# A change to a kernel

A Trainium2 kernel in raw Bass. Each change is traced through the code before it is run; then its result is given, and at the end why.

## The inputs

From the reference program:

~~~python
D_MODEL = 1024
BATCH = 1
SEQ = 512
DEPTH = 1
MEM_LEN = 256
HEAD_DIM = 64
NSA_HEADS = 16
NSA_KV_GROUPS = 4
NSA_HPG = NSA_HEADS // NSA_KV_GROUPS
CMP_LEN = 32
CMP_STRIDE = 16
CMP_HIDDEN = 256
SEL_BLOCK = 64
SEL_TOPK = 8
WINDOW = 512
Q_BLOCK = 128
ROPE_THETA = 500000.0
ROPE_DIM = HEAD_DIM // 4
RNN_WIDTH = D_MODEL
RNN_BLOCKS = 16
RNN_BLOCK_DIM = RNN_WIDTH // RNN_BLOCKS
CONV_WIDTH = 4
RGLRU_C = 8.0
XATTN_HEADS = 4
XATTN_WIDTH = XATTN_HEADS * HEAD_DIM
D_FF = 4 * D_MODEL
N_BRANCHES = 3
RMS_EPS = 1e-6
NSA_Q = NSA_HEADS * HEAD_DIM
NSA_KV = NSA_KV_GROUPS * HEAD_DIM
NSA_GATES = NSA_HEADS * 3
IN_WIDTHS = (NSA_Q, NSA_KV, NSA_KV, NSA_KV, NSA_KV, NSA_KV, NSA_KV, NSA_GATES,
             RNN_WIDTH, RNN_WIDTH, XATTN_WIDTH, N_BRANCHES * D_MODEL)
D_IN = sum(IN_WIDTHS)
DEPTH_2 = 2
SSM_WIDTH = 512
SSM_GROUP = 16
SSM_GROUPS = SSM_WIDTH // SSM_GROUP
SSM_STATE = 64
LOG_DT_MIN = math.log(1e-3)
LOG_DT_MAX = math.log(1e-1)
ATTN_HEADS = 8
D_FF_2 = 2816
def setup_inputs(seed=0):
    out = dict(first_inputs(seed))
    for name, value in second_inputs(seed + 1).items():
        if name != "x":
            out[name + "_2"] = value
    return out
def setup_inputs(seed=0):
    import zlib
    import numpy as np
    out = dict(_drawn_inputs(seed))
    spreads = {}
    factors = {'g_mix': 7.248,
     'cmp_pos_k': 8.0,
     'cmp_pos_v': 28.111,
     'b_rg_a': 8.0,
     'b_rg_i': 8.0,
     'g_mem': 8.0,
     'g_mlp': 2.957,
     'g_final': 2.69,
     'mod_b_2': 2.959,
     'norm_pre_2': 4.381,
     'norm_post_2': 5.799,
     'ssm_a_re_2': 64.0,
     'ssm_a_im_2': 12.371,
     'ssm_log_dt_2': 17.417,
     'ssm_b_re_2': 22.168,
     'ssm_b_im_2': 27.854,
     'ssm_c_re_2': 24.095,
     'ssm_c_im_2': 24.708}
    for name, (base, spread) in spreads.items():
        noise = np.random.default_rng([zlib.crc32(name.encode()), seed]).standard_normal(out[name].shape)
        drawn = base * np.exp(spread * noise) if base else spread * noise
        out[name] = __import__('jax').numpy.asarray(drawn.astype(out[name].dtype))
    for name, factor in factors.items():
        out[name] = (out[name] * factor).astype(out[name].dtype)
    return out
~~~

## The kernel

This version passes the check below. Parts that the changes do not touch are left out, as marked.

~~~python
import math
from contextlib import ExitStack
import numpy as np
import concourse.bass as bass
from concourse import mybir
F32 = mybir.dt.float32
F32R = mybir.dt.float32r
BF16 = mybir.dt.bfloat16
ALU = mybir.AluOpType
ACT = mybir.ActivationFunctionType
AX = mybir.AxisListType
NEG = -1e30
EPS = 1e-6
SC = 0.125
NH = 16
NCMP = 31
CF = {}
CB = {}
PR = {}
def _cols(table, items):
    at = 0
    for name, n in items:
        table[name] = (at, n)
# ... lines 24 to 30 stand in the diff
                 ("ssm_d", 8), ("fb", 2), ("are", 64), ("aim", 64), ("ldt", 64), ("pos_k", 16), ("pos_v", 16)])
class Eng:
    def __init__(self, handle, sem):
        self.h, self.sem, self.n, self.q, self.seen, self.gate = handle, sem, 0, [], {}, []
    def need(self, waits):
        out = []
        for sem, v in list(flat(waits)) + self.gate:
            if v > self.seen.get(id(sem), 0):
                self.seen[id(sem)] = v
                out.append((sem, v))
        self.gate = []
        return out
    def do(self, waits, fn, sig=True):
        self.q.append((self.need(waits), fn, self.sem if sig else None, 1))
        if sig:
            self.n += 1
        return (self.sem, self.n)
    def now(self):
        return (self.sem, self.n)
    def run(self, eng):
        for waits, fn, sem, k in self.q:
            for s, v in waits:
                eng.wait_ge(s, v)
            ins = fn()
            if sem is not None:
                ins.then_inc(sem, k)
# ... lines 57 to 67 left out
    def take(self):
        return self.free_list.pop(0)
    def give(self, tile, toks):
        self.free_list.append((tile, toks))
def program(nc, A, out):
    ctx = ExitStack()
    with ctx:
        def sb(name, shape, dt=F32):
            return ctx.enter_context(nc.sbuf_tensor(name, shape, dt))
        def sem(name):
            return ctx.enter_context(nc.semaphore(name))
        pe = Eng(nc.tensor, sem("s_pe"))
        act = Eng(nc.scalar, sem("s_act"))
        dve = Eng(nc.vector, sem("s_dve"))
        pool = Eng(nc.gpsimd, sem("s_pool"))
        sp = Eng(nc.sync, sem("s_sp"))
        comp = [pe, act, dve, pool]
# ... lines 85 to 88 left out
        XH = sb("XH", [128, 8, 512], F32R)
        XL = sb("XL", [128, 8, 512], F32R)
# ... lines 91 to 94 left out
        macc = sb("macc", [128, 768])
        modc = [sb(f"modc{i}", [128, 24]) for i in range(6)]
        NT = 7
# ... lines 98 to 104 stand in the diff
        BIG = sb("BIG", [128, 16384])
        banks = [ctx.enter_context(nc.psum_tensor(f"pb{i}", [128, 512], F32)) for i in range(8)]
        W = Ring([(t, [sem(f"sw{i}"), 0]) for i, t in enumerate(wslots)])
        M = Ring([(t, [sem(f"sm{i}"), 0]) for i, t in enumerate(mslots)])
        T = Ring(tmps)
        P = Ring(whl)
        B = Ring(banks)
        s_ld = [sem("s_ld"), 0]
        s_x = [sem("s_x"), 0]
        s_m = [sem("s_m"), 0]
        s_c = [sem("s_c"), 0]
        s_out = [sem("s_out"), 0]
        def c(name, a=0, b=None, rows=128):
            o, n = CF[name]
            return cf[0:rows, o + a:o + (n if b is None else b)]
# ... lines 120 to 122 left out
        def p(name, i=0, n=1, rows=128):
            o, _ = PR[name]
            return pr[0:rows, o + i:o + i + n]
# ... lines 126 to 131 stand in the diff
            while len(later) > keep:
                later.pop(0)()
        def sync_all():
            run_later()
            toks = [e.now() for e in comp if e.n]
# ... lines 137 to 139 left out
        def load(src, n):
            (t, box), waits = W.take()
            tok = dma(waits, box, t[:, 0:n], src)
            return (t, box), tok
        def tt(e, waits, o, a, b, op):
            return e.do(waits, lambda: e.h.tensor_tensor(o, a, b, op))
        def ts(e, waits, o, a, s1, s2, op0, op1=None):
            if op1 is None:
                return e.do(waits, lambda: e.h.tensor_scalar(o, a, s1, None, op0))
            return e.do(waits, lambda: e.h.tensor_scalar(o, a, s1, s2, op0, op1))
        def stt(waits, o, a, s, b, op0, op1):
            return dve.do(waits, lambda: nc.vector.scalar_tensor_tensor(out=o, in0=a, scalar=s, in1=b, op0=op0, op1=op1))
        def actf(waits, o, a, f, **kw):
            return act.do(waits, lambda: nc.scalar.activation(o, a, f, **kw))
        def red(waits, o, a, op):
            return dve.do(waits, lambda: nc.vector.tensor_reduce(o, a, AX.X, op))
        def cpy(waits, o, a):
            return dve.do(waits, lambda: nc.vector.tensor_copy(o, a))
        def rcp(waits, o, a):
            return dve.do(waits, lambda: nc.vector.reciprocal(o, a))
        def mm(waits, o, l, r, start, stop, sig=False):
            return pe.do(waits, lambda: nc.tensor.matmul(o, l, r, start=start, stop=stop), sig)
# ... lines 162 to 174 stand in the diff
            (h, l), w = P.take()
            a = actf([tok, w], h[:, 0:n], slot[0][:, 0:n], ACT.Copy)
# ... lines 177 to 180 left out
        def gemm(src, kts, widths, rhs, waits, done, n=512, nxt=None):
            split = isinstance(rhs, tuple)
            at = 0
            cur = None
            if split:
                cur = ready.pop() if ready else prep(src(0), kts * widths[0])
            for g, w in enumerate(widths):
                if split:
                    (hi, lo), tok = cur
                    if g + 1 < len(widths):
                        cur = prep(src(g + 1), kts * widths[g + 1])
                    elif nxt is not None:
                        ready.append(prep(*nxt))
                else:
                    slot, tok = load(src(g), kts * w)
                for j in range(0, w, 128):
                    m = min(128, w - j)
                    bank, bw = B.take()
                    for k in range(kts):
                        cs = slice(k * w + j, k * w + j + m)
                        fin = k == kts - 1
                        wk = [tok, bw, waits[k] if isinstance(waits, list) and len(waits) == kts else waits]
                        if split:
                            mm(wk, bank[0:m, 0:n], hi[:, cs], rhs[0](k), k == 0, False)
                            mm(None, bank[0:m, 0:n], hi[:, cs], rhs[1](k), False, False)
                            last = mm(None, bank[0:m, 0:n], lo[:, cs], rhs[0](k), False, fin, fin)
                        else:
                            last = mm(wk, bank[0:m, 0:n], slot[0][:, cs], rhs(k), k == 0, fin, fin)
                    n_old = len(later)
                    B.give(bank, done(at, bank, last))
                    run_later(len(later) - n_old)
                    at += 1
                    tick()
                if split:
                    P.give((hi, lo), [last])
                else:
                    W.give(slot, [last])
        def gemm_tok(src, w, waits, done, lhs=None, nt=4, kts=8, nxt=None):
# ... lines 219 to 225 left out
            for t in range(nt):
                bank, bw = B.take()
                for k in range(kts):
                    cs = slice(k * w, (k + 1) * w)
                    fin = k == kts - 1
                    if split:
                        mm([tok, bw, waits], bank[:, 0:w], lhs[0](k, t), hi[:, cs], k == 0, False)
                        mm(None, bank[:, 0:w], lhs[0](k, t), lo[:, cs], False, False)
                        last = mm(None, bank[:, 0:w], lhs[1](k, t), hi[:, cs], False, fin, fin)
                    else:
                        last = mm([tok, bw, waits], bank[:, 0:w], lhs(k, t), slot[0][:, cs], k == 0, fin, fin)
# ... lines 237 to 244 left out
        def cut(waits, hi, lo, x, e=None, free=None):
            a = actf([waits, free], hi, x, ACT.Copy)
            return [tt(e or dve, [a], lo, x, hi.bitcast(F32), ALU.subtract)]
        def square(src, k, wait, n):
            t, tw = T.take()
            sq = actf([tw, wait], t[:, 0:n], src(k), ACT.Square)
# ... lines 251 to 255 left out
        def rms(src, waits, n=512, sums=None):
            if sums is None:
                bank, bw = B.take()
                for k in range(8):
                    w = waits[k] if isinstance(waits, list) and len(waits) == 8 else waits
# ... lines 261 to 311 left out
        background[0] = mod_all()
# ... lines 313 to 317 left out
        def log1p_exp_neg_abs(waits, o, x, rows, n, u1, u2, u3):
            a = actf(waits, u1, x, ACT.Abs)
# ... lines 320 to 336 left out
        def big(at, *shape):
            n = int(np.prod(shape))
            v = BIG[:, at:at + n]
            if len(shape) == 2:
                return v.rearrange("p (a b) -> p a b", a=shape[0])
            return v
        qT = big(0, 8, 512)
        ksd = big(4096, 4, 512)
        kwd = big(6144, 4, 512)
        V = big(8192, 4, 512)
# ... lines 347 to 349 left out
        kcT = big(14336 + 256, 124)
        Vc = big(14336 + 384, 4, 64)
# ... lines 352 to 357 stand in the diff
        r = rms(lambda k: hT[:, k, :], None)
        def norm_cut(r, g):
# ... lines 360 to 367 left out
        tu = norm_cut(r, "g_mix")
        U = (lambda k: XH[:, k, :], lambda k: XL[:, k, :])
# ... lines 370 to 372 left out
        gemm_tok(A["w_v"][0], 256, tu, v_done(0), Ut, nxt=(A["w_v"][1], 2048))
        gemm_tok(A["w_v"][1], 256, tu, v_done(1), Ut, nxt=(A["w_g"], 384))
# ... lines 375 to 383 stand in the diff
                t1, w1 = T.take()
                x1 = tt(pool, [a, w1], t1[:, 0:n], t0[:, 0:n], C, ALU.mult)
                x2 = tt(dve, [m, x1], t0[:, 0:n], b2[:, 0:n], S, ALU.mult)
                B.give(b2, [x2])
                end = write(t1[:, 0:n], t0[:, 0:n], [x1, x2])
                T.give(t0, end)
                T.give(t1, end)
            later.append(turn)
            return [a]
        def k_done(j, bank, tok):
            dst = (ksd, kwd)[j // 2]
            def write(a, b, w):
# ... lines 396 to 403 left out
        def c_done(j, bank, tok):
            dst = kvd[j // 2]
# ... lines 406 to 411 left out
            return e
        gemm(lambda g: A["w_c"][g], 8, [256] * 2, U, tu, c_done, nxt=(A["w_q"][0], 2048))
# ... lines 414 to 424 stand in the diff
            tok = [x[1] for x in sl]
            bp, bpw = B.take()
            pc = newcols(2)
# ... lines 428 to 432 left out
            for m in range(2):
                bank, bw = B.take()
                for k in range(16):
                    src = kvd[kv][:, :, 2 * k:2 * k + 16 * 30 + 1:16]
                    last = mm([tok, bw], bank[:, 0:124].rearrange("p (g n) -> p g n", g=4),
                              w1[m][:, k, :], src, k == 0, k == 15, k == 15)
                a = actf([last, pbt], hcmp[kv][:, m, :], bank[:, 0:124], ACT.Gelu_apprx_tanh,
                         bias=pc[:, m:m + 1])
# ... lines 441 to 445 left out
        bank, bw = B.take()
# ... lines 447 to 452 left out
        bank, bw = B.take()
# ... lines 454 to 461 left out
        def stat():
            stc[0] = (stc[0] + 1) % 4
            return stc[0]
        def unit(i, branches, dst, extra=None, first_wait=None, cross=False):
            sts = []
            ps = []
            pts = []
            for (ql, kr, w, masked, pad, vf, gc) in branches:
                bank, bw = B.take()
                if masked:
                    mm([bw, first_wait], bank[:, 0:w], ql, kr, True, False)
                    s = mm(None, bank[:, w - 128:w], cbf("ident"), cbf("causal"), False, True, True)
                else:
                    s = mm([bw, first_wait], bank[:, 0:w], ql, kr, True, True, True)
                sts.append([bank, s])
            yield
            k4 = stat()
            base = st[:, 16 * k4:16 * k4 + 16]
# ... lines 480 to 515 stand in the diff
                bank, bw = B.take()
                for kb in range(w // 128):
# ... lines 518 to 520 left out
                t2, tw = T.take()
# ... lines 522 to 542 left out
                T.give(t2, [last])
            a = actf([last], d, o, ACT.Copy)
# ... lines 545 to 555 stand in the diff
                if len(flight) > 1:
                    for _ in flight.pop(0):
                        pass
                next(u)
                flight.append(u)
                tick()
            while drain and flight:
                next(flight[-1], None)
                for _ in flight.pop(0):
# ... lines 565 to 570 stand in the diff
            for j in (0, 2, 1, 3):
                h = 4 * g + j
                b0 = 64 * (h % 2)
                s = mm([bw, s if j == 1 else None], bank[:, j * 31:(j + 1) * 31],
# ... lines 575 to 581 stand in the diff
            a = red([s, st_free[k4]], base[:, 0:4], bv, ALU.max)
# ... lines 583 to 620 stand in the diff
        for x in XP:
            dve.do(None, lambda x=x: nc.vector.memset(x[:, 0:3], 0.0))
# ... lines 623 to 671 left out
        toks = sync_all()
        memT = big(4096, 8, 256)
        kx = big(6144, 2, 256)
        Vx = big(6656, 2, 256)
        qx = big(7168, 2, 512)
# ... lines 677 to 685 stand in the diff
        def kx_done(j, bank, tok):
            return [actf([tok], kx[:, j, :], bank[:, 0:256], ACT.Copy)]
# ... lines 688 to 692 left out
        us = []
        for h in range(4):
            for i in range(4):
                b0 = 64 * (h % 2)
                br = [(qx[b0:b0 + 64, h // 2, i * 128:(i + 1) * 128], kx[b0:b0 + 64, h // 2, :], 256, False, False,
# ... lines 698 to 722 left out
        tw = [cut([ym[k], pe.now()], XH[:, k, :], XL[:, k, :], yrnn[:, k, :], pool) for k in range(8)]
# ... lines 724 to 730 left out
        tu = norm_cut(r, "g_mlp")
        HU = (lambda k: HH[:, k, :], lambda k: HL[:, k, :])
        for q in range(4):
# ... lines 734 to 745 left out
            gemm(lambda g: A["w_dn"][q, g], 8, [256] * 4, HU, [th[k] for k in range(8)], add_h,
                 nxt=(A["w_up"][4 * q + 4], 2048) if q < 3 else (A["f_in"][0, 0], 2048))
# ... lines 748 to 790 left out
        def summer():
            sums = []
            def add_sq(j, tok):
# ... lines 794 to 800 left out
                later.append(go)
# ... lines 802 to 807 stand in the diff
            for q, nk in enumerate((8, 8, 6)):
# ... lines 809 to 831 left out
                gemm(lambda g: A["f_in"][i, 8 * q + g], 8, [256] * nk, U, tu, gu_done,
                     nxt=(A["f_out"][i, 0][:, 2048 * q:2048 * q + 256 * nk], 256 * nk))
                nx = (A["f_in"][i, 8 * q + 8], 2048) if q < 2 else after
                gemm(lambda g: A["f_out"][i, g][:, 2048 * q:2048 * q + 256 * nk], nk, [256] * 4, HU,
# ... lines 836 to 847 stand in the diff
            P2 = float(np.float32(2 * math.pi - P1))
# ... lines 849 to 910 stand in the diff
            KI = ki.unsqueeze(2).to_broadcast([128, 32, 16])
# ... lines 912 to 934 left out
            T.give(t2, [y])
# ... lines 936 to 942 stand in the diff
            gy = us
            ya = big(4096, 8, 512)
# ... lines 945 to 970 stand in the diff
            v16 = lambda t: t[:, 0:128].rearrange("p (a b) -> p a b", a=8)
            made, drawn, outs = {}, {}, {}
            yb_ = {}
            def outer(g):
                co, si = tabs[g % 3]
# ... lines 976 to 984 left out
                v = tt(pool, None, v16(si), A_s, B_c, ALU.mult)
                x = tt(pool, [x, y], co[:, 0:128], co[:, 0:128], u1, ALU.subtract)
# ... lines 987 to 1003 stand in the diff
                b1, bw1 = B.take()
                m1 = mm([tU, tb, bw1], b1[:, :], BA1[r0:r0 + 32, i, :], us[r0:r0 + 32, ft, :], True, True, True)
# ... lines 1006 to 1008 left out
            def states(g):
                co, si = tabs[g % 3]
                b1, m1, b2, m2 = drawn.pop(g)
                (wa, wa_w), (wc, wc_w), (wd, wd_w) = Wt.take(), Wt.take(), Wt.take()
                x1 = tt(dve, [m1, made[g], wa_w], wa, b1[:, :], co, ALU.mult)
# ... lines 1014 to 1024 stand in the diff
                ft, r0, e_ = g // 8, 32 * ((g % 8) // 2), g % 2
                wa, wc, wd, p1, p2 = outs.pop(g)
# ... lines 1027 to 1035 left out
                if g % 8 == 7:
                    t, w = T.take()
                    x = stt([m, w], t[:, :], us[:, ft, :], p("ssm_d", 4 * l + ft), ybank[:, :], ALU.mult, ALU.add)
                    B.give(ybank, [x])
                    x = actf([x], gy[:, ft, :], t[:, :], ACT.Gelu_apprx_tanh)
# ... lines 1041 to 1056 stand in the diff
            read(31)
            tg = act.now()
# ... lines 1059 to 1073 left out
            toks = sync_all()
            qA = big(8192, 8, 512)
            kA = big(12288, 8, 512)
            Vt = big(2048, 4, 512)
# ... lines 1078 to 1087 stand in the diff
            f1, w1 = T.take()
            f2, w2 = T.take()
            f3, w3 = T.take()
# ... lines 1091 to 1094 left out
            a = log1p_exp_neg_abs([dve.now(), w1, w2, w3, w4], f4[0:8, :], fx[0:8, :], 8, 512, f1[0:8, :], f2[0:8, :],
                                  f3[0:8, :])
# ... lines 1097 to 1111 stand in the diff
            gemm_tok(A["m_v"][l, 0], 256, tu, vt_done(0), Ut, nxt=(A["m_v"][l, 1], 2048))
            gemm_tok(A["m_v"][l, 1], 256, tu, vt_done(1), Ut)
            sync_all()
            us_ = []
            for i in range(4):
                for h in range(8):
                    b0 = 64 * (h % 2)
                    w = 128 * (i + 1)
                    br = [(qA[0:66, h, i * 128:(i + 1) * 128], kA[0:66, h, 0:w], w, True, False,
# ... lines 1121 to 1152 left out
                return [a]
            tw = [cut([tm[k], pe.now()], XH[:, k, :], XL[:, k, :], mg[:, k, :], pool) for k in range(8)]
# ... lines 1155 to 1161 stand in the diff
            ffn(l, 1, 2, (A["f_in"][2, 0], 2048) if l == 0 else None)
        while background[0] is not None:
# ... lines 1164 to 1168 left out
        def _(eng):
            sp.run(eng)
        @block.tensor
        def _(eng):
            pe.run(eng)
        @block.vector
        def _(eng):
            dve.run(eng)
        @block.scalar
        def _(eng):
            act.run(eng)
        @block.gpsimd
        def _(eng):
            pool.run(eng)
def _consts():
    cf = np.zeros((128, NCF), np.float32)
    def put(name, v):
        o, n = CF[name]
        cf[:, o:o + n] = v
# ... lines 1188 to 1191 left out
    def rope(pos):
        ang = (pos.astype(np.float32)[:, None] * inv[None, :]).astype(np.float32)
        C = np.ones((128, len(pos)), np.float32)
        S = np.zeros((128, len(pos)), np.float32)
        for b in (0, 64):
            for hh in (0, 8):
                C[b + hh:b + hh + 8] = np.cos(ang.astype(np.float64)).T
                S[b + hh:b + hh + 8] = np.sin(ang.astype(np.float64)).T
        return C, S
    C, S = rope(np.arange(512))
    put("ropeC", C)
    put("ropeS", S)
    C, S = rope(np.arange(NCMP) * 16 + 31)
    put("cmpC", np.tile(C, (1, 4)))
    put("cmpS", np.tile(S, (1, 4)))
    R = np.zeros((128, 128), np.float32)
    for b in (0, 64):
        for m in range(8):
            R[b + m + 8, b + m] = -1.0
# ... lines 1211 to 1217 stand in the diff
    cb[:, o:o + n] = np.eye(128)
    o, n = CB["causal"]
# ... lines 1220 to 1222 left out
    end = np.arange(NCMP) * 16 + 31
# ... lines 1224 to 1234 left out
def _layout(I):
# ... lines 1236 to 1239 left out
    def put(name, v, i=0):
        o, _ = PR[name]
        pr[0:v.shape[0], o + i:o + i + v.shape[1]] = v
# ... lines 1243 to 1301 left out
    S = lambda fn: np.stack([fn(l) for l in range(2)])
# ... lines 1303 to 1320 left out
        cc = [f(n)[l].transpose(2, 0, 1).reshape(64, 512) for n in ("ssm_c_re_2", "ssm_c_im_2")]
# ... lines 1322 to 1326 left out
def kernel(**inputs):
# ... lines 1328 to 1331 left out
    A = {k: nc.dram_tensor(f"in_{k}", v.shape, mybir.dt.from_np(v.dtype), kind="ExternalInput").ap()
# ... lines 1333 to 1338 left out
~~~

## The check

Each version is built for the chip and then run in the instruction-level simulator with its race detector on. The run must end, and the outputs must be finite and agree with the reference within bounds. A version can fail by a data race, a semaphore race, a deadlock, NaN or inf, wrong values, a read of memory that it has not written, or a refusal by the build. The simulator fills memory that was never written with NaN and refuses most reads of bytes that still belong to an earlier tile.

## Change 1, to the kernel above

~~~diff
--- before.py
+++ after.py
@@ -24,7 +24,7 @@
         at += n
     return at
 NCF = _cols(CF, [("ident", 128), ("ropeC", 512), ("ropeS", 512), ("rot", 128), ("cmpC", 124), ("cmpS", 124),
-                 ("padmax", 4), ("cnt", 4), ("mean", 128), ("one", 1)])
+                 ("padmax", 4), ("padscale", 4), ("cnt", 4), ("mean", 128), ("one", 1)])
 NCB = _cols(CB, [("ident", 128), ("causal", 128), ("cmask", 4 * 124)])
 NPR = _cols(PR, [("g_mix", 8), ("g_mlp", 8), ("g_final", 8), ("g_mem", 8), ("conv_w", 32), ("conv_b", 8),
                  ("b_a", 8), ("b_i", 8), ("lam", 8), ("mod_b", 144), ("npre", 48), ("npost", 48), ("c", 8),
@@ -98,7 +98,7 @@
         tmps = [sb(f"tmp{i}", [128, 512]) for i in range(NT)]
         rst = sb("rst", [128, 512])
         cols = sb("cols", [128, 400])
-        st = sb("st", [128, 64])
+        st = sb("st", [128, 80])
         with nc.sbuf_tensor("HH", [128, 8, 512], F32R) as HH, nc.sbuf_tensor("HL", [128, 8, 512], F32R) as HL, \
                 nc.sbuf_tensor("YT", [128, 8, 512], F32) as YT:
             pass
@@ -126,6 +126,10 @@
         def dma(waits, box, dst, src):
             box[1] += 16
             sp.q.append((sp.need(waits), lambda: nc.sync.dma_start(dst, src), box[0], 16))
+            return (box[0], box[1])
+        def adma(waits, box, dst, src):
+            box[1] += 16
+            act.q.append((act.need(waits), lambda: nc.scalar.dma_start(dst, src), box[0], 16))
             return (box[0], box[1])
         later = []
         def run_later(keep=0):
@@ -162,13 +166,12 @@
         def tp(waits, o, i, idn, sig=False):
             return pe.do(waits, lambda: nc.tensor.transpose(o, i, idn), sig)
         background = [None]
-        def tick(n=1):
-            for _ in range(n):
-                if background[0] is not None:
-                    try:
-                        next(background[0])
-                    except StopIteration:
-                        background[0] = None
+        jobs = []
+        def tick():
+            if background[0] is not None and next(background[0], 1) == 1:
+                background[0] = None
+            if jobs and next(jobs[0], 1) == 1:
+                jobs.pop(0)
         ready = []
         def prep(src, n):
             slot, tok = load(src, n)
@@ -352,6 +355,8 @@
         gate = big(14336 + 640, 4, 48)
         hcmp = [big(14336 + 832, 2, 124), big(14336 + 1080, 2, 124)]
         w2s = [big(14336 + 1328, 2, 128), big(14336 + 1584, 2, 64)]
+        dma(None, s_ld, w2s[0][:, :, :], A["cmp_k2"].rearrange("p (a b) -> p a b", a=2))
+        t_w2 = dma(None, s_ld, w2s[1][:, :, :], A["cmp_v2"].rearrange("p (a b) -> p a b", a=2))
         PcTs = [big(14336 + 832 + 512 * i, 512) for i in range(2)]
         PcS = big(14336 + 1856, 124)
         XP = [big(4096 + 516 * i, 516) for i in range(2)]
@@ -375,9 +380,9 @@
         def g_done(t, bank, tok):
             return [actf([tok], gate[:, t, :], bank[:, 0:48], ACT.Sigmoid)]
         gemm_tok(A["w_g"], 48, tu, g_done, Ut, nxt=(A["w_k"][0], 2048))
-        def rope(bank, tok, C, S, n, write):
+        def rope(bank, tok, C, S, n, write, scale=1.0):
             t0, w0 = T.take()
-            a = actf([tok, w0], t0[:, 0:n], bank[:, 0:n], ACT.Copy)
+            a = actf([tok, w0], t0[:, 0:n], bank[:, 0:n], ACT.Copy, scale=scale)
             def turn():
                 b2, bw = B.take()
                 m = mm([a, bw], b2[:, 0:n], c("rot"), t0[:, 0:n], True, True, True)
@@ -414,11 +419,9 @@
         def q_done(j, bank, tok):
             def write(a, b, w):
                 return [tt(dve, w, qT[:, j, :], a, b, ALU.add)]
-            return rope(bank, tok, c("ropeC"), c("ropeS"), 512, write)
+            return rope(bank, tok, c("ropeC"), c("ropeS"), 512, write, SC)
         gemm(lambda g: A["w_q"][g], 8, [256] * 4, U, tu, q_done)
         sync_all()
-        t_w2 = dma([e.now() for e in comp], s_ld, w2s[0][:, :, :], A["cmp_k2"].rearrange("p (a b) -> p a b", a=2))
-        t_w2 = dma(None, s_ld, w2s[1][:, :, :], A["cmp_v2"].rearrange("p (a b) -> p a b", a=2))
         for kv in range(2):
             sl = [load(A["cmp_1"][kv, m], 2048) for m in range(2)]
             w1 = [x[0][0][:, :].rearrange("p (k n) -> p k n", k=16) for x in sl]
@@ -480,36 +483,32 @@
             nb = len(branches)
             for j, (ql, kr, w, masked, pad, vf, gc) in enumerate(branches):
                 bank, s = sts[j]
-                mx = dve.do([s, st_free[k4]], lambda j=j, bank=bank, w=w:
-                            nc.vector.tensor_reduce(base[:, j:j + 1], bank[:, 0:w], AX.X, ALU.max))
+                nm = dve.do([s, st_free[k4]], lambda j=j, bank=bank, w=w: nc.vector.tensor_reduce(
+                    base[:, j:j + 1], bank[:, 0:w], AX.X, ALU.max, negate=True))
                 if pad:
-                    nm = ts(dve, [mx], base[:, 2 + j:3 + j], base[:, j:j + 1], c("padmax", i, i + 1), -SC,
-                            ALU.max, ALU.mult)
-                else:
-                    nm = ts(dve, [mx], base[:, 2 + j:3 + j], base[:, j:j + 1], -SC, None, ALU.mult)
+                    nm = ts(dve, [nm], base[:, j:j + 1], base[:, j:j + 1], c("padmax", i, i + 1), None, ALU.min)
                 t, tw = T.take()
-                e = actf([nm, tw], t[:, 0:w], bank[:, 0:w], ACT.Exp, bias=base[:, 2 + j:3 + j], scale=SC,
+                e = actf([nm, tw], t[:, 0:w], bank[:, 0:w], ACT.Exp, bias=base[:, j:j + 1],
                          accum_out=base[:, 4 + j:5 + j])
                 B.give(bank, [e])
                 if pad:
-                    a = actf([nm], base[:, 6:7], base[:, 2 + j:3 + j], ACT.Exp)
-                    a = ts(dve, [a], base[:, 7:8], base[:, 6:7], 3e38, c("cnt", i, i + 1), ALU.min, ALU.mult)
-                    e2 = tt(dve, [a, e], base[:, 4 + j:5 + j], base[:, 4 + j:5 + j], base[:, 7:8], ALU.add)
+                    a = actf([nm], base[:, 6:7], base[:, j:j + 1], ACT.Exp, scale=c("padscale", i, i + 1))
+                    e2 = stt([a, e], base[:, 4 + j:5 + j], base[:, 6:7], c("cnt", i, i + 1),
+                             base[:, 4 + j:5 + j], ALU.mult, ALU.add)
                 else:
                     e2 = e
                 ps.append((t, w, e2))
-            a = ts(dve, [x[2] for x in ps], base[:, 8:8 + nb], base[:, 4:4 + nb], 1e-30, None, ALU.max)
-            a = rcp([a], base[:, 10:10 + nb], base[:, 8:8 + nb])
+            a = rcp([x[2] for x in ps], base[:, 10:10 + nb], base[:, 4:4 + nb])
+            f = base[:, 12:12 + nb]
             if branches[0][6] is not None:
-                a = tt(dve, [a], base[:, 12:12 + nb], base[:, 10:10 + nb], branches[0][6], ALU.mult)
-                f = base[:, 12:12 + nb]
+                a = stt([a], f, base[:, 10:10 + nb], 1e30, branches[0][6], ALU.min, ALU.mult)
             else:
-                f = base[:, 10:10 + nb]
+                a = ts(dve, [a], f, base[:, 10:10 + nb], 1e30, None, ALU.min)
             sc = []
             for j in range(nb):
                 t, w, e2 = ps[j]
-                sc.append(ts(dve, [a], t[:, 0:w], t[:, 0:w], f[:, j:j + 1], None, ALU.mult))
-            st_free[k4] = [sc[-1]]
+                sc.append(ts(pool if j == 1 else dve, [a], t[:, 0:w], t[:, 0:w], f[:, j:j + 1], None, ALU.mult))
+            st_free[k4] = list(sc)
             yield
             for j in range(nb):
                 t, w, _ = ps[j]
@@ -545,11 +544,13 @@
             B.give(bank, [a])
             if extra is not None:
                 pct_use[extra[3]] = last
-        st_free = [[] for _ in range(4)]
+        st_free = [[] for _ in range(5)]
         flight = []
         def pipeline(units, drain=True):
             for u in units:
                 u = u()
+                if u is None:
+                    continue
                 next(u)
                 if len(flight) > 0:
                     next(flight[-1])
@@ -565,6 +566,7 @@
                     pass
         pct_free = [[]]
         pct_use = {}
+        pct_tok = {}
         def cmp_unit(g, i, PcT, before):
             bank, bw = B.take()
             s = None
@@ -575,7 +577,7 @@
                        qT[b0:b0 + 64, h // 2, i * 128:(i + 1) * 128], kcT[b0:b0 + 64, g * 31:(g + 1) * 31],
                        j == 0, False, j == 2)
             s = mm(None, bank[:, 0:124], cbf("ident"), cbf("cmask", i * 124, i * 124 + 124), False, True, True)
-            k4 = stat()
+            k4 = 4
             base = st[:, 16 * k4:16 * k4 + 16]
             bv = bank[:, 0:124].rearrange("p (h n) -> p h n", h=4)
             pv = PcS.rearrange("p (h n) -> p h n", h=4)
@@ -583,38 +585,49 @@
             a = ts(dve, [a], base[:, 0:4], base[:, 0:4], 0.5 * NEG, None, ALU.max)
             a = tt(dve, [a, pct_free[0]], pv, bv, base[:, 0:4].unsqueeze(2).to_broadcast([128, 4, 31]), ALU.subtract)
             B.give(bank, [a])
-            a = actf([a], PcS, PcS, ACT.Exp, scale=SC)
+            a = actf([a], PcS, PcS, ACT.Exp)
             a = red([a], base[:, 4:8], pv, ALU.add)
             a = ts(dve, [a], base[:, 4:8], base[:, 4:8], 1e-30, None, ALU.max)
             a = rcp([a], base[:, 8:12], base[:, 4:8])
             a = tt(dve, [a], base[:, 8:12], base[:, 8:12], gate[:, i, 12 * g:12 * g + 12:3], ALU.mult)
             a = tt(dve, [a], pv, pv, base[:, 8:12].unsqueeze(2).to_broadcast([128, 4, 31]), ALU.mult)
             st_free[k4] = [a]
+            yield
             bank, bw = B.take()
             for j in range(4):
                 s = tp([a, bw], bank[0:31, j * 128:(j + 1) * 128], PcS[:, j * 31:(j + 1) * 31], c("ident"), j == 3)
             a = cpy([s, before], PcT[0:31, :], bank[0:31, :])
             B.give(bank, [a])
             pct_free[0] = [s]
-            return a
-        for i in range(4):
-            for g in range(4):
-                n = 4 * i + g
-                PcT = PcTs[n % 2]
-                ct = cmp_unit(g, i, PcT, pct_use.get(n - 2))
-                us = []
-                for j in range(4):
-                    h = 4 * g + j
-                    b0 = 64 * (h % 2)
-                    w = 128 * (i + 1)
-                    ql = qT[b0:b0 + 64, h // 2, i * 128:(i + 1) * 128]
-                    br = [(ql, ksd[b0:b0 + 64, g, 0:w], w, True, False,
-                           (lambda kb, g=g: V[:, kb, g * 64:(g + 1) * 64]), gate[:, i, 3 * h + 1:3 * h + 3]),
-                          (ql, kwd[b0:b0 + 64, g, 0:w], w, True, True,
-                           (lambda kb, g=g: V[:, kb, 256 + g * 64:256 + (g + 1) * 64]), None)]
-                    ex = (Vc[0:31, g, :], PcT[0:31, j * 128:(j + 1) * 128], ct, n)
-                    us.append(lambda i=i, br=br, b0=b0, ql=ql, ex=ex: unit(i, br, (b0, ql), ex))
-                pipeline(us, i == 3 and g == 3)
+            pct_tok[4 * i + g] = a
+        def cmp_at(n):
+            return cmp_unit(n % 4, n // 4, PcTs[n % 2], pct_use.get(n - 2))
+        cg = cmp_at(0)
+        next(cg)
+        next(cg, None)
+        us = []
+        hold_c = {}
+        def first_half(n):
+            hold_c[n] = cmp_at(n)
+            next(hold_c[n])
+        for n in range(16):
+            i, g = n // 4, n % 4
+            for j in range(4):
+                if n < 15 and j == 2:
+                    us.append(lambda n=n: first_half(n + 1))
+                if n < 15 and j == 3:
+                    us.append(lambda n=n: next(hold_c[n + 1], None))
+                h = 4 * g + j
+                b0 = 64 * (h % 2)
+                w = 128 * (i + 1)
+                ql = qT[b0:b0 + 64, h // 2, i * 128:(i + 1) * 128]
+                br = [(ql, ksd[b0:b0 + 64, g, 0:w], w, True, False,
+                       (lambda kb, g=g: V[:, kb, g * 64:(g + 1) * 64]), gate[:, i, 3 * h + 1:3 * h + 3]),
+                      (ql, kwd[b0:b0 + 64, g, 0:w], w, True, True,
+                       (lambda kb, g=g: V[:, kb, 256 + g * 64:256 + (g + 1) * 64]), None)]
+                us.append(lambda i=i, br=br, b0=b0, ql=ql, g=g, j=j, n=n: unit(
+                    i, br, (b0, ql), (Vc[0:31, g, :], PcTs[n % 2][0:31, j * 128:(j + 1) * 128], pct_tok[n], n)))
+        pipeline(us)
         sync_all()
         slot_rg, tok_rg = load(A["w_rg"], 2048)
         wrg = slot_rg[0][:, 0:2048].rearrange("p (a k n) -> p a k n", a=2, k=8)
@@ -677,9 +690,9 @@
         ox = big(8192, 2, 512)
         yx = big(4096, 8, 512)
         def qx_done(j, bank, tok):
-            return [actf([tok], qx[:, j, :], bank[:, :], ACT.Copy)]
+            return [actf([tok], qx[:, j, :], bank[:, :], ACT.Copy, scale=SC)]
         gemm(lambda g: A["w_qx"], 8, [256], U, tu, qx_done)
-        t_mem = dma(toks, s_m, memT[:, :, :], A["mem"].rearrange("p (k t) -> p k t", k=8))
+        t_mem = adma(toks, s_m, memT[:, :, :], A["mem"].rearrange("p (k t) -> p k t", k=8))
         r = rms(lambda k: memT[:, k, :], [t_mem], 256)
         tm = [stt([r], memT[:, k, :], memT[:, k, :], p("g_mem", k), rst[:, 0:256], ALU.mult, ALU.mult)
               for k in range(8)]
@@ -802,6 +815,8 @@
             return add_sq, sums
         def ffn(l, f, s, after):
             tu = pre(l, s)
+            if f == 0:
+                jobs.append(sin_setup(l))
             i = l * 2 + f
             ty = [None] * 8
             add_sq, sums = summer()
@@ -836,12 +851,25 @@
                      [th[k] for k in range(nk)], y_done, nxt=nx)
             run_later()
             post(l, s, 0.5, sums)
-        def sin_tables(l):
-            w = lambda i: sm[:, 32 * i:32 * i + 32]
-            ar, dt, th_, q, T_, em, rr, s1, s2, c1, t, d2 = [w(i) for i in range(12)]
-            a = actf(None, dt, p("ldt", 32 * l, 32), ACT.Exp)
-            b = ts(dve, None, ar, p("are", 32 * l, 32), -1e-4, None, ALU.min)
+        setup_tok = {}
+        C1, C2 = big(12288, 32, 32), big(13312, 32, 32)
+        bc, bs = [big(14336 + 512 * i, 32, 16) for i in range(2)]
+        ac, asn = [big(15360 + 256 * i, 32, 8) for i in range(2)]
+        pwp = big(15872, 4, 32)
+        nsin = big(16000, 2, 32)
+        rrp, krp, kip = [big(16064 + 32 * i, 32) for i in range(3)]
+        def sin_setup(l):
+            smt, smw = T.take()
+            pwt, pww = T.take()
+            w = lambda i: smt[:, 32 * i:32 * i + 32]
+            pw = lambda i: (pwp[:, i - 14, :] if i >= 14 else pwt[:, 32 * i:32 * i + 32])
+            free = [e.now() for e in comp]
+            ar, dt, th_, q, T_, em, _, s1, s2, c1, t, d2 = [w(i) for i in range(12)]
+            rr = rrp
+            a = actf([smw, pww, free], dt, p("ldt", 32 * l, 32), ACT.Exp)
+            b = ts(dve, [smw, pww, free], ar, p("are", 32 * l, 32), -1e-4, None, ALU.min)
             x = tt(dve, [a], th_, p("aim", 32 * l, 32), dt, ALU.mult)
+            yield
             x = ts(dve, [x], q, th_, 1.0 / (2 * math.pi), 12582912.0, ALU.mult, ALU.add)
             x = ts(dve, [x], q, q, -12582912.0, None, ALU.add)
             P1 = 6.28125
@@ -849,62 +877,84 @@
             P3 = 2 * math.pi - P1 - P2
             for P in (P1, P2, P3):
                 x = stt([x], th_, q, -P, th_, ALU.mult, ALU.add)
+                yield
             x = ts(dve, [x], th_, th_, 3.1415925, -3.1415925, ALU.min, ALU.max)
             a1 = actf([x], s1, th_, ACT.Sin)
             a2 = actf([a1], s2, th_, ACT.Sin, scale=0.5)
+            yield
             y = tt(dve, [b, a], T_, ar, dt, ALU.mult)
             a3 = actf([y], T_, T_, ACT.Tanh, scale=0.5)
             y = ts(dve, [a3], em, T_, -1.0, 1.0, ALU.mult, ALU.add)
+            yield
             y = rcp([y], em, em)
             y = tt(dve, [y], em, em, T_, ALU.mult)
             y = ts(dve, [y], em, em, 2.0, None, ALU.mult)
+            yield
             y = ts(dve, [y], rr, em, 1.0, None, ALU.add)
             x = tt(dve, [a2], s2, s2, s2, ALU.mult)
             x = ts(dve, [x], s2, s2, -2.0, None, ALU.mult)
+            yield
             x = ts(dve, [x], c1, s2, 1.0, None, ALU.add)
-            nre, nim, kr, ki, ai = [w(i) for i in (3, 1, 4, 10, 2)]
+            nre, nim, ai = [w(i) for i in (3, 1, 2)]
+            kr, ki = krp, kip
             x = tt(dve, [x, y], nre, em, c1, ALU.mult)
             x = tt(dve, [x], nre, nre, s2, ALU.add)
+            yield
             x = tt(dve, [x, a1], nim, rr, s1, ALU.mult)
             AI = p("aim", 32 * l, 32)
             x = tt(dve, [x], d2, ar, ar, ALU.mult)
             x = tt(dve, [x], ai, AI, AI, ALU.mult)
+            yield
             x = tt(dve, [x], d2, d2, ai, ALU.add)
             x = rcp([x], d2, d2)
             x = tt(dve, [x, a3], kr, nre, ar, ALU.mult)
+            yield
             x = tt(dve, [x], ai, nim, AI, ALU.mult)
             x = tt(dve, [x], kr, kr, ai, ALU.add)
             x = tt(dve, [x], kr, kr, d2, ALU.mult)
+            yield
             x = tt(dve, [x], ki, nim, ar, ALU.mult)
             x = tt(dve, [x], ai, nre, AI, ALU.mult)
             x = tt(dve, [x], ki, ki, ai, ALU.subtract)
+            yield
             x = tt(dve, [x], ki, ki, d2, ALU.mult)
-            x = dve.do([x], lambda: nc.vector.tensor_copy(pw[:, 0, :], c1))
-            x = dve.do([x], lambda: nc.vector.tensor_copy(pw[:, 1, :], s1))
+            x = dve.do([x], lambda: nc.vector.tensor_copy(pw(0), c1))
+            x = dve.do([x], lambda: nc.vector.tensor_copy(pw(1), s1))
+            yield
             for n in range(1, 9):
-                cp, sp_ = pw[:, 2 * n - 2, :], pw[:, 2 * n - 1, :]
+                cp, sp_ = pw(2 * n - 2), pw(2 * n - 1)
                 x = tt(dve, [x], ai, sp_, sp_, ALU.mult)
-                x = tt(dve, [x], pw[:, 2 * n, :], cp, cp, ALU.mult)
-                x = tt(dve, [x], pw[:, 2 * n, :], pw[:, 2 * n, :], ai, ALU.subtract)
-                x = stt([x], pw[:, 2 * n + 1, :], cp, 2.0, sp_, ALU.mult, ALU.mult)
-            x = ts(dve, [x], nsin[:, 0, :], pw[:, 15, :], -1.0, None, ALU.mult)
-            x = ts(dve, [x], nsin[:, 1, :], pw[:, 17, :], -1.0, None, ALU.mult)
+                x = tt(dve, [x], pw(2 * n), cp, cp, ALU.mult)
+                x = tt(dve, [x], pw(2 * n), pw(2 * n), ai, ALU.subtract)
+                yield
+                x = stt([x], pw(2 * n + 1), cp, 2.0, sp_, ALU.mult, ALU.mult)
+            x = ts(dve, [x], nsin[:, 0, :], pw(15), -1.0, None, ALU.mult)
+            x = ts(dve, [x], nsin[:, 1, :], pw(17), -1.0, None, ALU.mult)
+            yield
             for (tc, tsn, n0, steps) in ((bc, bs, 0, 4), (ac, asn, 4, 3)):
                 x = dve.do([x], lambda tc=tc: nc.vector.memset(tc[:, :, 0:1], 1.0))
                 x = dve.do([x], lambda tsn=tsn: nc.vector.memset(tsn[:, :, 0:1], 0.0))
                 for k in range(steps):
                     m = 1 << k
-                    pc = pw[:, 2 * (n0 + k), :].unsqueeze(2).to_broadcast([128, 32, m])
-                    ps = pw[:, 2 * (n0 + k) + 1, :].unsqueeze(2).to_broadcast([128, 32, m])
+                    pc = pw(2 * (n0 + k)).unsqueeze(2).to_broadcast([128, 32, m])
+                    ps = pw(2 * (n0 + k) + 1).unsqueeze(2).to_broadcast([128, 32, m])
                     t1, w1 = T.take()
                     tv = t1[:, 0:32 * m].rearrange("p (g m) -> p g m", g=32)
                     x = tt(dve, [x, w1], tv, tsn[:, :, 0:m], ps, ALU.mult)
+                    yield
                     x = tt(dve, [x], tc[:, :, m:2 * m], tc[:, :, 0:m], pc, ALU.mult)
                     x = tt(dve, [x], tc[:, :, m:2 * m], tc[:, :, m:2 * m], tv, ALU.subtract)
                     x = tt(dve, [x], tv, tsn[:, :, 0:m], pc, ALU.mult)
+                    yield
                     x = tt(dve, [x], tsn[:, :, m:2 * m], tc[:, :, 0:m], ps, ALU.mult)
                     x = tt(dve, [x], tsn[:, :, m:2 * m], tsn[:, :, m:2 * m], tv, ALU.add)
                     T.give(t1, [x])
+            T.give(smt, [x])
+            T.give(pwt, [x])
+            setup_tok[l] = x
+        def sin_out(l):
+            kr, ki = krp, kip
+            x = setup_tok[l]
             cre = craw[:, 0:512].rearrange("p (g n) -> p g n", g=32)
             cim = craw[:, 512:1024].rearrange("p (g n) -> p g n", g=32)
             KR = kr.unsqueeze(2).to_broadcast([128, 32, 16])
@@ -936,7 +986,9 @@
             T.give(t3, [y])
             return y
         def mixer(l):
-            nonlocal sm, pw, nsin, bc, bs, ac, asn, craw, C1, C2, t_cr
+            while l not in setup_tok:
+                tick()
+            nonlocal craw, t_cr
             s = 1
             tu = pre(l, s)
             us = big(0, 4, 512)
@@ -945,26 +997,19 @@
             BA1 = big(8192, 8, 128)
             BA2 = big(9216, 8, 128)
             craw = big(10240, 1024)
-            C1 = big(11264, 32, 32)
-            C2 = big(12288, 32, 32)
             tabs = [(big(4096 + 1024 * i, 512), big(4608 + 1024 * i, 512)) for i in range(3)]
-            sm = big(13312, 384)
-            pw = big(13696, 18, 32)
-            nsin = big(14272, 2, 32)
-            bc, bs = [big(14336 + 512 * i, 32, 16) for i in range(2)]
-            ac, asn = [big(15360 + 256 * i, 32, 8) for i in range(2)]
             wb = [big(x, 512) for x in (2048, 2560, 3072, 3584, 7168, 7680)]
             toks = [e.now() for e in comp]
-            t_cr = dma(toks, s_ld, craw[:, :], A["ssm_c"][l])
-            t_ba = dma(None, s_ld, BA1[:, :, :], A["ssm_b"][l].rearrange("p (a b) -> p a b", a=8))
+            t_cr = adma(toks, s_ld, craw[:, :], A["ssm_c"][l])
+            t_ba = adma(None, s_ld, BA1[:, :, :], A["ssm_b"][l].rearrange("p (a b) -> p a b", a=8))
             def u_done(j, bank, tok):
                 return [actf([tok], us[:, j, :], bank[:, :], ACT.Copy)]
             gemm(lambda g: A["m_u"][l, g], 8, [256] * 2, U, tu, u_done)
             tU = act.now()
-            tt1 = sin_tables(l)
+            tt1 = sin_out(l)
             a = dve.do([t_ba], lambda: nc.vector.tensor_copy(BA2[:, :, 0:64], BA1[:, :, 64:128]))
             tb = ts(dve, None, BA2[:, :, 64:128], BA1[:, :, 0:64], -1.0, None, ALU.mult)
-            rr = sm[:, 192:224]
+            rr = rrp
             tab_free = [[] for _ in range(3)]
             Wt = Ring(wb)
             sync_all()
@@ -987,17 +1032,17 @@
                 y = tt(pool, [z, v], si[:, 0:128], si[:, 0:128], u2, ALU.add)
                 T.give(t1, [x, y])
                 made[g] = [x, y]
-            def double(g):
+            def double(g, n):
                 co, si = tabs[g % 3]
-                tok = made[g]
-                for n, row in ((128, 14), (256, 16)):
-                    cc, ss, ns = pw[:, row, g:g + 1], pw[:, row + 1, g:g + 1], nsin[:, row // 2 - 7, g:g + 1]
-                    z = actf([tok, tab_free[g % 3]], co[:, n:2 * n], co[:, 0:n], ACT.Copy, scale=cc)
-                    z2 = actf(None, si[:, n:2 * n], si[:, 0:n], ACT.Copy, scale=cc)
+                tok, row = made[g], 14 if n == 128 else 16
+                cc, ss, ns = pwp[:, row - 14, g:g + 1], pwp[:, row - 13, g:g + 1], nsin[:, row // 2 - 7, g:g + 1]
+                z = actf([tok, tab_free[g % 3]], co[:, n:2 * n], co[:, 0:n], ACT.Copy, scale=cc)
+                z2 = actf(None, si[:, n:2 * n], si[:, 0:n], ACT.Copy, scale=cc)
+                def finish():
                     x = stt([z, tok], co[:, n:2 * n], si[:, 0:n], ns, co[:, n:2 * n], ALU.mult, ALU.add)
                     y = stt([z2], si[:, n:2 * n], co[:, 0:n], ss, si[:, n:2 * n], ALU.mult, ALU.add)
-                    tok = [x, y]
-                made[g] = tok
+                    made[g] = [x, y]
+                return finish
             def drive(g):
                 ft, r0 = g // 8, 32 * ((g % 8) // 2)
                 i = 2 * ft + g % 2
@@ -1014,11 +1059,16 @@
                 x2 = tt(dve, [m2, wc_w], wc, b2[:, :], si, ALU.mult)
                 B.give(b1, [x1])
                 B.give(b2, [x2])
+                if g + 1 < 32:
+                    double(g + 1, 128)()
                 x = tt(dve, [x1, x2], wa, wa, wc, ALU.add)
+                end = double(g + 1, 256) if g + 1 < 32 else None
                 h = dve.do([x], lambda: nc.vector.tensor_tensor_scan(
                     wc, rr[:, g:g + 1].to_broadcast([128, 512]), wa, 0.0, ALU.mult, ALU.add))
                 p2 = tt(pool, [h, wd_w], wd, wc, si, ALU.mult)
                 p1 = tt(dve, [h], wa, wc, co, ALU.mult)
+                if end is not None:
+                    end()
                 tab_free[g % 3] = [p1, p2]
                 outs[g] = (wa, wc, wd, p1, p2)
             def read(g):
@@ -1041,16 +1091,15 @@
                     T.give(t, [x])
             outer(0)
             outer(1)
-            double(0)
+            double(0, 128)()
+            double(0, 256)()
             drive(0)
             for g in range(32):
                 if g + 1 < 32:
                     drive(g + 1)
-                if g + 1 < 32:
-                    double(g + 1)
-                states(g)
                 if g + 2 < 32:
                     outer(g + 2)
+                states(g)
                 if g > 0:
                     read(g - 1)
                 tick()
@@ -1078,10 +1127,10 @@
             ao = big(0, 4, 512)
             dve.do(None, lambda: nc.vector.memset(qA[64:66, :, :], 1.0))
             t_ms = dve.do(None, lambda: nc.vector.memset(kA[64:66, :, :], 1.0))
-            def qk_done(dst):
+            def qk_done(dst, scale):
                 def done(j, bank, tok):
-                    a = actf([tok], dst[0:64, 2 * j, :], bank[0:64, :], ACT.Copy)
-                    b = dve.do([a], lambda: nc.vector.tensor_copy(dst[0:64, 2 * j + 1, :], bank[64:128, :]))
+                    a = actf([tok], dst[0:64, 2 * j, :], bank[0:64, :], ACT.Copy, scale=scale)
+                    b = ts(dve, [a], dst[0:64, 2 * j + 1, :], bank[64:128, :], scale, None, ALU.mult)
                     return [a, b]
                 return done
             fx, w0 = T.take()
@@ -1097,15 +1146,14 @@
             a = stt([a], fx[0:8, :], fx[0:8, :], 0.0, f4[0:8, :], ALU.min, ALU.subtract)
             a = dve.do([a], lambda: nc.vector.tensor_tensor_scan(
                 f1[0:8, :], c("one", rows=8).to_broadcast([8, 512]), fx[0:8, :], 0.0, ALU.mult, ALU.add))
-            b = ts(dve, [a], f2[0:8, :], f1[0:8, :], -8.0, None, ALU.mult)
-            a = ts(dve, [a], f3[0:8, :], f1[0:8, :], 8.0, None, ALU.mult)
+            b = ts(dve, [a], f2[0:8, :], f1[0:8, :], -1.0, None, ALU.mult)
             for h in range(8):
-                dma([a, b, t_ms], s_ld, qA[65:66, h, :], f3[h:h + 1, :])
-                t_aug = dma(None, s_ld, kA[64:65, h, :], f2[h:h + 1, :])
+                adma([a, b, t_ms], s_ld, qA[65:66, h, :], f1[h:h + 1, :])
+                t_aug = adma(None, s_ld, kA[64:65, h, :], f2[h:h + 1, :])
             for f in (fx, f1, f2, f3, f4):
                 T.give(f, [t_aug])
-            gemm(lambda g: A["m_q"][l, g], 8, [256] * 2, U, tu, qk_done(qA), nxt=(A["m_k"][l, 0], 2048))
-            gemm(lambda g: A["m_k"][l, g], 8, [256] * 2, U, tu, qk_done(kA), nxt=(A["m_v"][l, 0], 2048))
+            gemm(lambda g: A["m_q"][l, g], 8, [256] * 2, U, tu, qk_done(qA, SC), nxt=(A["m_k"][l, 0], 2048))
+            gemm(lambda g: A["m_k"][l, g], 8, [256] * 2, U, tu, qk_done(kA, 1.0), nxt=(A["m_v"][l, 0], 2048))
             def vt_done(half):
                 return lambda t, bank, tok: [actf([tok], Vt[:, t, 256 * half:256 * half + 256], bank[:, 0:256],
                                                   ACT.Copy)]
@@ -1155,7 +1203,7 @@
             gemm(lambda g: A["m_o"][l, g], 8, [256] * 4, U, tw, y_done, nxt=(A["f_in"][2 * l + 1, 0], 2048))
             run_later()
             post(l, s, 1.0, sums)
-        sm = pw = nsin = bc = bs = ac = asn = craw = C1 = C2 = t_cr = None
+        craw = t_cr = None
         for l in range(2):
             ffn(l, 0, 0, (A["m_u"][l, 0], 2048))
             mixer(l)
@@ -1211,7 +1259,8 @@
             R[b + m, b + m + 8] = 1.0
     put("rot", R)
     t = np.arange(512).reshape(4, 128).T
-    put("padmax", np.where(t < 511, 0.0, NEG))
+    put("padmax", np.where(t < 511, 0.0, -NEG))
+    put("padscale", np.where(t < 511, 1.0, 0.0))
     put("cnt", 511.0 - t)
     cb = np.zeros((128, NCB), np.float32)
     o, n = CB["ident"]
~~~

### Trace

1. Hunks in order.
 - CF gains `padscale` (4 columns of `cf`), and `st` grows from 64 to 80 columns.
 - `adma` issues DMAs from the ACT queue. `tick` is rewritten and gains `jobs`.
 - The two `w2s` DMAs move to the start without waits. They touch BIG 15664..16048 and `s_ld`.
 - `rope` gains `scale`, and q is scaled by SC.
 - `unit` uses `negate=True`, a new pad path and one Pool scaling.
 - `st_free` has 5 entries. `cmp_unit` becomes a generator on slot 4, started ahead through `us`.
 - `qx` is scaled, and `memT` is loaded through `adma`.
 - `sin_tables` is split into `sin_setup` (a job) and `sin_out`, with new BIG addresses.
 - `double` is split in two; `outer(g + 2)` moves ahead of `states(g)`.
 - `qk_done` takes a scale, and the augmentation DMAs use `f1`, `f2` and ACT. The constants are rewritten.

2. Early `w2s`. Does anything own those bytes? `w2s[0]` is BIG 15664..15920 and `w2s[1]` 15920..16048. HH, HL and YT are allocated and released just before BIG; they span 12288 columns and end below. `gate` (14976..15168) and `hcmp` (15168..15664) end at 15664. PcTs (15168..16192) overlap, but their first write is `cpy([s, before], ...)`, where `s` is a PE transpose issued after the compression matmuls that read `w2s`. `t_w2` keeps its name, and its value covers both DMAs.

3. Could the extra `s_ld` increments satisfy an earlier wait on the constants? The constant loads and their waits are left out. The Trainium skill warns that two DMAs in flight on one semaphore can fill each other's count. Yet the version before already puts `t_cr` and `t_ba` in flight together on `s_ld` from one queue. Its `craw` products, finished before `dve.do([t_ba], ...)`, evidently need the lower value alone. The printed lines establish no failure of the check here; a residual risk stays.

4. Does `adma` mix queues on `s_ld`? Its first use there waits `toks`, which is every compute engine's count, and PE's comes after its use of `w2s`. So the SP increments precede the ACT ones, and later printed `s_ld` DMAs are all ACT. The eight pairs for qA and kA are followed by `t_aug`, whose value counts all sixteen. `T.give(f, [t_aug])` therefore holds f1 and f2 long enough.

5. Softmax algebra. `base[j]` = -max. With pad and t<511, `padmax` is 0, so min(-mx, 0) = -max(mx, 0). At t=511 `padmax` is +1e30, which leaves -mx. `padscale` is then 0, giving exp(0) = 1 times cnt 0. For t<511 the exponential is at most 1 and cannot overflow. Can the denominator be 0 without the removed max? If the shift is mx the sum is at least 1; if it is 0, cnt is at least 1. No infinity arises, and `min 1e30` is a further bound. Columns 0-1, 4-5, 6, 10-11 and 12-13 are disjoint and inside 16.

6. SC. `t0` is scaled before both `rot` and the C product, so all of qT is scaled once; Exp loses its `scale=SC` in `unit` and `cmp_unit` alike. `qx` is scaled in its copy. In the mixer, qA rows 0..63 get SC on both halves (ACT and `ts`), kA gets 1.0, and the augmentation becomes +cum and -cum instead of 8 times each. This is consistent.

7. Pool `ts` for j=1. Its operands are SBUF tmps and an SBUF [128,1] scalar, so nothing touches PSUM. It waits `a`, which follows every e2. `st_free[k4] = list(sc)` now waits on both engines. The transposes that read `t` stand in left-out lines, so whether each takes `sc[j]` is unseen.

8. `cmp_unit` ahead of time. For n=1, `first_half(1)` runs before unit (0,2), the second half before (0,3), and `pct_tok[1]` is read lazily in unit (1,0). It exists by then. `pct_use.get(n - 2)` for n=2 is read before unit (1,2). While (1,1) was processed, flight was [(0,3),(1,0)], and `flight.pop(0)` finished (0,3). So the final use of PcTs[0] is known and the copy waits on it. At n=15 no further half is queued. PcS is guarded by `pct_free`, set in each second half before the next first half. Slot 4 is columns 64..79 of the 80. `first_half` returns None, as does `next(..., None)`, and `continue` skips both.

9. Bank takes. The cmp bank is given back before the yield, so nothing is held across units. Every wait names an instruction emitted earlier, so no cycle forms.

10. `sin_setup`. `smt` needs 384 columns and `pwt` 14*32 = 448, both within 512. Rows 14..17 go to `pwp`. The `ac` tables use pw(8)..pw(13) and `bc` uses pw(0)..pw(7). `kr`, `ki` and `rr` move to 16064..16160. The first ACT and DVE operations wait `free`, and the rest chain through x, y, a1 to a3. During `ffn` HH, HL and YT reach 12288 only, while the setup writes from 14336 up. kA (12288..16384) of layer 0 is read before the next `ffn`, and `free` covers it. C1 and C2 at 12288..14336 are written in `sin_out`, before kA is formed.

11. Does the job starve T? It holds two tmps, and a third in the table loops, of seven. The `ffn` takes are left out; `run_later(len(later) - n_old)` keeps few deferred, so four left look enough. Ticks: 2 per 256 columns gives 44 for `f_in`, plus 24 for `f_out`, making 68. The job has about 37 yields, so it ends inside `ffn`; `while l not in setup_tok` closes it anyway.

12. `double`. At g=0, `made[0]` comes from both initial calls. `states(0)` issues double(1,128) with its finish, then the 256 ACT part, whose `tok` is the new [x, y]. `end()` sets `made[1]` before `states(1)` reads it. In `pwp[:, row - 14]`, rows 14 and 16 give 0/1 and 2/3, and `nsin` 0 and 1. A middle trip g=10: `outer(12)` reuses tab 0, last read by `states(9)`, whose `tab_free` is already set. At g=31 the guards skip both parts.

13. Leftovers. `padscale` is put with shape (128,4). The removed `sm` and `pw` have no printed reader left. `tick()` has no argument in any printed call. `memT` through `adma` waits the same `toks`. SBUF grows by about 80 bytes per partition; the total cannot be formed.

14. Weighing. No certain fault emerged. The riskiest new access is the unwaited `w2s` load sharing `s_ld`; its bytes are free and `t_w2` covers its reads. Next comes T pressure, relieved by `T.give(smt, [x])`. A pass is the forecast, with the unseen semaphore wait as the main doubt.

Verdict before the run: it passes the check (chance of passing: 72 in 100).

### Result

The version failed with a semaphore race.

~~~text
SemaphoreRace: DVE (I-20329) waits for semaphore $110 s_ld >= 48, which can be met by Activation (I-25379) (incremented it to 48) and also by Activation (I-25380) (incremented it to 64): on hardware the wait may pass after either.
~~~

## Trying a fix

Step 3 named this pair. After the two w2s increments, t_cr counts 48 (I-25379) and t_ba counts 64 (I-25380), both unordered on Activation; DVE's I-20329 waits 48, likely for craw in sin_out. The adma lines, not earlier sin_setup, expose it. One token counting both increments, 64, is the needed repair.

~~~diff
--- before.py
+++ after.py
@@ -1001,6 +1001,6 @@
             wb = [big(x, 512) for x in (2048, 2560, 3072, 3584, 7168, 7680)]
             toks = [e.now() for e in comp]
-            t_cr = adma(toks, s_ld, craw[:, :], A["ssm_c"][l])
-            t_ba = adma(None, s_ld, BA1[:, :, :], A["ssm_b"][l].rearrange("p (a b) -> p a b", a=8))
+            adma(toks, s_ld, craw[:, :], A["ssm_c"][l])
+            t_cr = t_ba = adma(None, s_ld, BA1[:, :, :], A["ssm_b"][l].rearrange("p (a b) -> p a b", a=8))
             def u_done(j, bank, tok):
                 return [actf([tok], us[:, j, :], bank[:, :], ACT.Copy)]
~~~

Both names now carry the full count, 64 in layer 0, so either load may finish first. The next s_ld increments wait for DVE results queued behind that wait. The w2s and augmentation groups already use their last value. No semaphore, space or dependency cycle is added. The main doubt is a later fault in the mixer or attention that the first message hid. Chance of passing: 77 in 100.

The patched version passed the check.

The pass confirms that counting both increments in `t_cr` removes the reported race. It does not test separately whether `adma` or "earlier sin_setup" exposed it; that part, like the placing of the wait in `sin_out`, rests on left-out lines. The patch cures the fault. The `craw` products now wait for BA1 too, which their data does not need. While both loads may be in flight on one semaphore, the lower count cannot name `craw` alone. The token for both is not the only repair, though: a semaphore for each load would do as well. The printed `w2s` and augmentation groups need no mending. The patched version was not run on a chip.

## Why change 1 failed

For a wait for at least a count, an uncounted increment is safe if it is ordered after the wait or after the counted increments. `adma(None, s_ld, ...)` gives neither, and nothing shows that both loads are complete before the wait. The message names exactly these two increments. The Trainium skill's DMA page gives the physical reason: each DMA posts up to 16 separate engine increments.

What likely protected the pair before (not run): a later m_u load on the SP queue was waited for by ACT's weight copy, and through ACT by DVE, before the `t_cr` wait. On the ACT queue no later DMA does this.

By the page a chip could read stale `craw` (not run), and one queue's completion order is no guarantee there.

The trace in hindsight. Step 3 reached the deciding pair and dismissed it. It noted that `craw` needs "the lower value alone", then relied on "the version before already puts `t_cr` and `t_ba` in flight together on `s_ld` from one queue". It assumed that moving the pair to another queue changed nothing. The printed hunk shows `dma` becoming `adma`, while `load` still calls `dma`; later weight loads thus no longer follow the pair on its queue.

Step 4 checked SP increments against ACT increments, but not the two ACT increments against each other. Step 14 put the risk on the `w2s` load; there `t_w2` is the last value, so waiting for it needs both. Step 3 could also have dropped the constant loads: the message's lower count is three increments of 16, and the two `w2s` loads and `t_cr` use them all. Step 11's counts of 68 ticks and 37 yields hold.

The patched version leaves both DMAs on the ACT queue and one semaphore, and changes only which count the `craw` products wait for.

To carry over. When DMAs move to another issuing queue, check each wait for a count below the last one issued on a shared semaphore: if a later DMA that is ordered neither after the wait nor after the counted increments may be in flight then, the wait does not identify its own DMA. Give each its own semaphore, or wait for the last count of the group.
